# A change to a kernel

A Trainium2 kernel in raw Bass. Each change is traced through the code before it is run; then its result is given, and at the end why.

## The inputs

From the reference program:

~~~python
D_MODEL = 1024
BATCH = 1
SEQ = 1024
DEPTH = 1
D_RNN = 512
N_RNN_BLOCKS = 8
RNN_BLOCK = D_RNN // N_RNN_BLOCKS
CONV_WIDTH = 4
LRU_C = 8.0
N_HEADS = 8
HEAD_DIM = 64
D_ATTN = N_HEADS * HEAD_DIM
N_IDX_HEADS = 8
IDX_DIM = 64
MAX_TOPK = 256
Q_BLOCK = 128
D_MIX = D_RNN + D_ATTN
SPLITS = (D_RNN, D_RNN, D_ATTN, HEAD_DIM, HEAD_DIM, D_ATTN, N_IDX_HEADS * IDX_DIM, IDX_DIM, N_IDX_HEADS)
D_IN = sum(SPLITS)
EPS = 1e-6
kernel_name = "hymba_rglru_dsa_adaln_block"
_drawn_inputs = setup_inputs
def setup_inputs(seed: int = 0) -> dict:
    key = jax.random.key(seed)
    ks = jax.random.split(key, 16)
    f32 = jnp.float32
    x = jax.random.normal(ks[0], (BATCH, SEQ, D_MODEL), f32)
    c = jax.random.normal(ks[1], (BATCH, D_MODEL), f32)
    norm_g = 1.0 + 0.02 * jax.random.normal(ks[2], (DEPTH, D_MODEL), f32)
    ada_w = jax.random.normal(ks[3], (DEPTH, D_MODEL, 3 * D_MODEL), f32) * (0.5 * D_MODEL ** -0.5)
    ada_b = 0.02 * jax.random.normal(ks[4], (DEPTH, 3 * D_MODEL), f32)
    w_in = jax.random.normal(ks[5], (DEPTH, D_MODEL, D_IN), f32) * (D_MODEL ** -0.5)
    conv_w = jax.random.normal(ks[6], (DEPTH, CONV_WIDTH, D_RNN), f32) * (CONV_WIDTH ** -0.5)
    conv_b = 0.02 * jax.random.normal(ks[7], (DEPTH, D_RNN), f32)
    lru_wx = jax.random.normal(ks[8], (DEPTH, N_RNN_BLOCKS, RNN_BLOCK, RNN_BLOCK), f32) * (RNN_BLOCK ** -0.5)
    lru_bx = 0.02 * jax.random.normal(ks[9], (DEPTH, D_RNN), f32)
    lru_wa = jax.random.normal(ks[10], (DEPTH, N_RNN_BLOCKS, RNN_BLOCK, RNN_BLOCK), f32) * (RNN_BLOCK ** -0.5)
    lru_ba = 0.02 * jax.random.normal(ks[11], (DEPTH, D_RNN), f32)
    a_c = jax.random.uniform(ks[12], (DEPTH, D_RNN), f32, 0.9, 0.999)
    a0 = a_c ** (1.0 / LRU_C)
    lru_a = jnp.log(a0) - jnp.log1p(-a0)
    w_out = jax.random.normal(ks[13], (DEPTH, D_MIX, D_MODEL), f32) * (D_MIX ** -0.5)
    final_g = 1.0 + 0.02 * jax.random.normal(ks[14], (D_MODEL,), f32)
    return {"x": x, "c": c, "norm_g": norm_g, "ada_w": ada_w, "ada_b": ada_b, "w_in": w_in,
            "conv_w": conv_w, "conv_b": conv_b, "lru_wx": lru_wx, "lru_bx": lru_bx,
            "lru_wa": lru_wa, "lru_ba": lru_ba, "lru_a": lru_a, "w_out": w_out, "final_g": final_g}
def setup_inputs(seed=0):
    import zlib
    import numpy as np
    out = dict(_drawn_inputs(seed))
    spreads = {}
    factors = {'norm_g': 8.0, 'conv_b': 3.405, 'lru_bx': 39.484, 'lru_ba': 41.867, 'final_g': 8.875}
    for name, (base, spread) in spreads.items():
        noise = np.random.default_rng([zlib.crc32(name.encode()), seed]).standard_normal(out[name].shape)
        drawn = base * np.exp(spread * noise) if base else spread * noise
        out[name] = __import__('jax').numpy.asarray(drawn.astype(out[name].dtype))
    for name, factor in factors.items():
        out[name] = (out[name] * factor).astype(out[name].dtype)
    return out
~~~

## The kernel

This version passes the check below. Parts that the changes do not touch are left out, as marked.

~~~python
from contextlib import ExitStack
import concourse.bass as bass
from concourse import mybir
F32 = mybir.dt.float32
F32R = mybir.dt.float32r
BF16 = mybir.dt.bfloat16
I32 = mybir.dt.int32
P = 128
S = 1024
D = 1024
KC = D // P
NT = S // P
HALF = 512
HD = 64
NH = 8
D_RNN = 512
CT = D_RNN // P
CONV = 4
LRU_C = 8.0
TOPK = 256
EPS = 1e-6
BIG = 3.0e38
MOD_GROUPS = [(0, 3), (3, KC)]
SEARCH_BITS = 31
UNROLL = 5
COL = dict(xr=0, gr=512, q=1024, kv=1536, ga=1664, qi=2176, kiwi=2688)
D_IN = 2760
TILES = [("kiwi", 0, 72)] + [("qi", p, P) for p in range(4)]
for _ct in range(CT):
    TILES += [("xr", _ct, P), ("gr", _ct, P)]
TILES += [("ga", _ct, P) for _ct in range(3)]
TILES += [("kv", 0, P), ("gate", 0, P)] + [("q", p, P) for p in range(4)] + [("ga", 3, P)]
NJ = len(TILES)
J = {(kind, n): j for j, (kind, n, _) in enumerate(TILES)}
SLAB = {}
for _j, (_kind, _n, _w) in enumerate(TILES):
    if _kind != "gate":
        SLAB[_j] = len(SLAB)
SLAB_TILE = {w: j for j, w in SLAB.items()}
NW = len(SLAB)
PICK = [2, 7, 6, 5, 4, 3]
EARLY = 2
ACT_COLS = (1, 2, 3)
EARLY_UNIT = 17
SEARCHES_PER_TILE = 4
UNITS = [(i, h) for a, b in ((7, 2), (6, 3), (5, 4)) for h in range(NH) for i in (a, b)]
def keys_of(i):
    return (i + 1) * P
SCORE_OFF = {i: sum(keys_of(t) for t in range(2, i)) for i in range(2, NT)}
BIAS_OFF = {i: sum(keys_of(t) for t in range(i)) for i in range(NT)}
RAW_KINDS = ("kiwi", "qi", "ga", "kv", "q")
RAW_USE = [j for j, t in enumerate(TILES) if t[0] in RAW_KINDS]
HALVES = [j for j in RAW_USE if TILES[j][0] != "ga"]
QS = [j for j in RAW_USE if TILES[j][0] in ("qi", "q")]
ATT = [1, 0, 7, 6, 5, 4, 3, 2]
LAG_T = 1
LAG_PV = LAG_T + 2
LAG_O = LAG_T + 3
LAG_Y = LAG_T + 10
LAG_OUT = LAG_T + 12
LAST_STEP = 64 + LAG_OUT
MASK_STEPS = {2 * n + 1: PICK.index(i) for n, i in enumerate(ATT[2:])}
OUT_START = 17
PIECES = {g: [2 * (g - OUT_START), 2 * (g - OUT_START) + 1] for g in range(OUT_START, 2 * OUT_START - LAG_OUT)}
PIECES.update({g: [g - LAG_OUT] for g in range(2 * OUT_START - LAG_OUT, LAST_STEP)})
LATE_TILE = J["ga", 2]
# ... lines 67 to 87 left out
RNN_STEPS = (5, 6, 7)
LAG = 0
LEAD = 8
OVERLAP = overlap_order()
SLOT = {}
# ... lines 93 to 98 left out
def pt_ring():
    uses = {}
    for g in range(LAST_STEP + 1):
        if g >= LAG_Y and (g - LAG_Y) % 8 == 0 and (g - LAG_Y) // 8 < NT:
            uses["Y", (g - LAG_Y) // 8, 0] = len(uses)
        if LAG_T <= g < 64 + LAG_T:
            i = ATT[(g - LAG_T) // 8]
            for b in range((keys_of(i) + HALF - 1) // HALF):
                uses["T", g - LAG_T, b] = len(uses)
    return uses
PT_USE = pt_ring()
def use_t(use):
    return sum(what == "T" and u < use for (what, n, b), u in PT_USE.items())
def last_t(g):
    return max(u for (what, n, b), u in PT_USE.items() if what == "T" and n == g)
PT_BY_USE = {u: key for key, u in PT_USE.items()}
def layer_kernel(nc, x, small, ada_w, ada_b, w_tiles, lru_wx, lru_wa, w_out, final_g, out):
    ALU = mybir.AluOpType
    ACT = mybir.ActivationFunctionType
    X = mybir.AxisListType.X
    with ExitStack() as ctx:
        def sem(name):
            return ctx.enter_context(nc.semaphore(name))
# ... lines 122 to 124 left out
        def region(size):
            at = free[0]
            free[0] += size
            assert free[0] <= end, (free[0], end)
            return at
        def sb(name, at, shape, dt=F32):
            t = nc.alloc_sbuf_tensor_at(name, shape, dt, offset=at)
            return t
        R_H = region(65536)
# ... lines 134 to 139 left out
        R_W = region(24576)
# ... lines 141 to 147 left out
        R_Q = region(32768)
# ... lines 149 to 151 left out
        R_K = region(8192)
        key_hi = sb("key_hi", R_K, [P, S], F32R)
        key_lo = sb("key_lo", R_K + 4096, [P, S], F32R)
        R_V = region(4096)
        lru_w = sb("lru_w", R_V, [P, 2, CT, P])
        v_pair = sb("v_pair", R_V, [P, NT, P], F32R)
        R_S = region(4 * sum(keys_of(i) for i in range(2, NT)))
# ... lines 159 to 163 left out
        R_B = region(2 * sum(keys_of(i) for i in range(NT)))
# ... lines 165 to 167 left out
        junk = {i: bias_sb[:, BIAS_OFF[i]:BIAS_OFF[i] + keys_of(i)] for i in range(NT)}
        R_R = region(12288)
# ... lines 170 to 175 left out
        x_res = [sb("x_res0", R_R, [P, D]), sb("x_res1", R_S, [P, D])]
        yr_hi = [sb(f"yr_hi{b}", R_S + 4096 + 2048 * b, [P, CT, P], F32R) for b in range(2)]
        pv_sb = [sb(f"pv{b}", R_R + 4096 + 1024 * b, [P, 2, P]) for b in range(2)]
        o_sb = sb("o_sb", R_R + 6144, [P, NH * HD])
        prob_late = sb("prob_late", R_S + 12288, [P, S])
        sq_junk = sb("sq_junk", R_S + 16384, [P, HALF], BF16)[:, :]
        at = (R_R + 8192, R_S + 8192)
        ya_hi = [sb(f"ya_hi{b}", at[b], [P, 4, P], F32R) for b in range(2)]
        ya_raw = [sb(f"ya_raw{b}", at[b] + 2048, [P, 4, P]) for b in range(2)]
        ya_lo = [sb(f"ya_lo{b}", at[b] + 2048, [P, 4, P], F32R) for b in range(2)]
        R_YR = region(16384)
        R_GA = region(16384)
        xt = sb("xt", R_YR, [P, KC, S])
        yr = sb("yr", R_YR, [P, CT, S])
        yr_lo = sb("yr_lo", R_YR, [P, CT, S], F32R)
        ga = sb("ga", R_GA, [P, 4, S])
        R_G = region(4096)
        rnn = {}
        for n, name in enumerate(("gr", "xc", "th")):
            rnn[name] = sb("rnn_" + name, R_GA + 4096 * n, [P, S])
        xp = sb("xp", R_GA + 12288, [P, S + CONV - 1])
        tg = xp[:, CONV - 1:]
        for n, name in enumerate(("gx", "a", "s")):
            rnn[name] = sb("rnn_" + name, R_R + 4096 * n, [P, S])
        gate_bc = sb("gate_bc", R_G, [P, D])
# ... lines 201 to 207 left out
        def tiny(n, dt=F32):
            used[0] += n
            assert used[0] <= 224
            t = tinies[:, used[0] - n:used[0]]
            return t if dt == F32 else t.bitcast(dt)
# ... lines 213 to 222 left out
        neg_thr = poly[:, 0:6]
        w_idx = tiny(NT * NH)
        nK = tiny(6)
        cnt = tiny(6)
        thr = tiny(6)
        cand = tiny(6)
        sign = tiny(6)
        pick = tiny(6)
        bit = tiny(6, I32)
        negmax = tiny(3)
        rsum = tiny(NH * 2)
        rinv = tiny(2)
        ssq = tiny(4)
        psum = [ctx.enter_context(nc.psum_tensor(f"bank{b}", [P, HALF], F32)) for b in range(8)]
        proj_ps = [nc_pair for nc_pair in ((0, 1), (2, 3))]
        small_in = sem("small_in")
        x_in = [sem(f"x_in{t}") for t in range(NT)]
        ada_in = [sem(f"ada_in{k}") for k in range(KC)]
        w_in_s = [sem(f"w_in{b}") for b in range(2)]
        lru_in = sem("lru_in")
        ident_ok = sem("ident_ok")
        consts_ok = sem("consts_ok")
        pad_ok = sem("pad_ok")
        sq_ok = sem("sq_ok")
        rstd_ok = sem("rstd_ok")
        pool_c = sem("pool_c")
        dve_c = sem("dve_c")
        act_c = sem("act_c")
        xn_ok = sem("xn_ok")
        xt_ps = sem("xt_ps")
        xt_act = sem("xt_act")
        tanh_c = sem("tanh_c")
        c_ok = sem("c_ok")
        mod_ps = sem("mod_ps")
        acc_ok = sem("acc_ok")
        h_full = sem("h_full")
        h_hi_ok = sem("h_hi_ok")
# ... lines 260 to 272 left out
        stacked = sem("stacked")
# ... lines 274 to 277 left out
        summed = sem("summed")
        masked = sem("masked")
# ... lines 280 to 282 left out
        rnn_dve = sem("rnn_dve")
# ... lines 284 to 287 left out
        sign_ok = sem("sign_ok")
        signed = sem("signed")
        cand_e = sem("cand_e")
        count_e = sem("count_e")
        counted_e = sem("counted_e")
        cand_a = sem("cand_a")
# ... lines 294 to 311 left out
        att_ps = sem("att_ps")
        att_min = sem("att_min")
        exp_ok = sem("exp_ok")
        t_ps = sem("t_ps")
        t_hi = sem("t_hi")
        t_lo = sem("t_lo")
        pv_ps = sem("pv_ps")
        pv_ok = sem("pv_ok")
        fold_ps = sem("fold_ps")
        rinv_ok = sem("rinv_ok")
        o_ok = sem("o_ok")
        ya_mul = sem("ya_mul")
        ya_hi_ok = sem("ya_hi_ok")
        ya_ok = sem("ya_ok")
        out_ps = sem("out_ps")
        x1_ok = sem("x1_ok")
        xres_in = [sem(f"xres_in{b}") for b in range(2)]
        sq1_ok = sem("sq1_ok")
        rstd1_ok = sem("rstd1_ok")
# ... lines 331 to 334 left out
        def bank(b, w=HALF):
            return psum[b][:, 0:w]
        def prob_of(g):
            return (prob[0], prob[1], prob_late if g >= 16 else prob_early)[g % 3]
        def f32(ap):
            return ap.bitcast(F32)
        block = ctx.enter_context(nc.Block())
        @block.sync
        def _(sp):
            def load_slab(w):
                kind, n, width = TILES[SLAB_TILE[w]]
                c0 = COL[kind] + n * P
                if w >= 2:
                    sp.wait_ge(w_split, w - 1)
                src = w_tiles[:, KC * c0:KC * (c0 + width)].rearrange("p (k c) -> p k c", k=KC)
                sp.dma_start(w_raw[w % 2][:, :, 0:width], src).then_inc(w_in_s[w % 2], 16)
# ... lines 351 to 364 left out
            for j in range(NJ):
# ... lines 366 to 375 left out
                if kind in ("qi", "q"):
                    sp.wait_ge(halves_ok, halves)
                    e, o = 2 * n, 2 * n + 1
                    for dst, src in ((qs[0:64, e, :], half_hi[0:64, :]), (qs[64:128, e, :], half_lo[0:64, :]),
                                     (qs[64:128, o, :], half_hi[64:128, :]), (qs[0:64, o, :], half_lo[64:128, :])):
                        sp.dma_start(f32(dst), f32(src)).then_inc(stacked, 16)
                if kind == "ga" and n == 1:
                    sp.wait_ge(slot_done, len(SLOT))
                    sp.dma_start(ada_g[:, :, :], ada_w[:, 2 * D:3 * D].rearrange("(k p) n -> p k n", p=P)
                                 ).then_inc(adag_in, 16)
                    sp.wait_ge(rnn_done, CT)
                    sp.dma_start(gate_b[:, :], ada_b[2 * D:3 * D].rearrange("(a d) -> a d", a=1)
                                 .partition_broadcast(P)).then_inc(gateb_in, 16)
# ... lines 389 to 392 left out
            sp.dma_start(fg_bc[:, :], final_g.rearrange("(a d) -> a d", a=1).partition_broadcast(P)).then_inc(fg_in, 16)
            sp.wait_ge(bias_ok, len(PICK))
            for ti in range(2):
                sp.dma_start(x_res[ti][:, :], x[ATT[ti] * P:(ATT[ti] + 1) * P, :]).then_inc(xres_in[ti], 16)
# ... lines 397 to 411 left out
        def _(pool):
            chained = [0]
            def link(ins):
                chained[0] += 1
                ins.then_inc(pool_c, 1)
                pool.wait_ge(pool_c, chained[0])
            link(nc.gpsimd.memset(ident[:, :], 0.0))
            nc.gpsimd.affine_select(out=ident[:, :], in_=ident[:, :], compare_op=ALU.not_equal, fill=1.0, base=0,
# ... lines 420 to 424 left out
            for t in range(NT):
                pool.wait_ge(sq_ok, t + 1)
                link(nc.gpsimd.tensor_scalar(ss[:, t:t + 1], ss[:, t:t + 1], 1.0 / D, EPS, ALU.mult, ALU.add))
                nc.gpsimd.tensor_tensor(rstd[:, t:t + 1], ss[:, t:t + 1], n_half[:, :], ALU.pow).then_inc(rstd_ok, 1)
            def split_slab(w):
                pool.wait_ge(w_in_s[w % 2], 16 * (w // 2 + 1))
                width = TILES[SLAB_TILE[w]][2]
                if w >= 2:
                    pool.wait_ge(proj_done, SLAB_TILE[w - 2] + 1)
                src, hi, lo = (t[w % 2][:, :, 0:width] for t in (w_raw, w_hi, w_lo))
                link(nc.gpsimd.tensor_scalar(hi, src, 1.0, None, ALU.mult))
                nc.gpsimd.tensor_tensor(lo, src, f32(hi), ALU.subtract).then_inc(w_split, 1)
            def causal(i):
                d = score_sb[:, SCORE_OFF[i] + i * P:SCORE_OFF[i] + keys_of(i)]
                nc.gpsimd.affine_select(out=d, in_=d, compare_op=ALU.is_ge, fill=-BIG, base=0,
                                        pattern=[[-1, P]], channel_multiplier=1).then_inc(masked, 1)
            split_slab(0)
            split_slab(1)
            stacks = 0
            for j in range(NJ):
                kind, n, width = TILES[j]
                if (kind, n) == ("gr", 1):
                    pool.wait_ge(summed, 2 * NH)
                    for i in PICK[:EARLY]:
                        causal(i)
                if j in SLAB and SLAB[j] + 2 < NW:
                    split_slab(SLAB[j] + 2)
                if kind == "gr":
                    gx, xc, gr = (rnn[name][:, :] for name in ("gx", "xc", "gr"))
                    pool.wait_ge(slot_free, SLOT["gates", n, 0] + 1)
                    nc.gpsimd.tensor_tensor(gx, gx, xc, ALU.mult).then_inc(rnn_pool, 1)
                    pool.wait_ge(act_rnn, 4 * n + 1)
                    nc.gpsimd.tensor_tensor(gr, gr, tg, ALU.mult).then_inc(rnn_pool, 1)
                if (kind, n) in [("xr", ct) for ct in range(1, CT)] + [("ga", 0)]:
                    ct = J[kind, n] // 2 - J["xr", 0] // 2 - 1
                    th, sq = rnn["th"][:, :], rnn["s"][:, :]
                    pool.wait_ge(rnn_dve, 3 * ct + 1)
                    nc.gpsimd.tensor_scalar(th, th, -1.0, 1.0, ALU.mult, ALU.add).then_inc(rnn_pool, 1)
                    pool.wait_ge(rnn_dve, 3 * ct + 2)
                    pool.wait_ge(rnn_pool, 4 * ct + 2)
                    nc.gpsimd.tensor_tensor(sq, sq, rnn["gx"][:, :], ALU.mult).then_inc(rnn_pool, 1)
                    pool.wait_ge(rnn_dve, 3 * ct + 3)
                    nc.gpsimd.tensor_tensor(yr[:, ct, :], yr[:, ct, :], rnn["gr"][:, :], ALU.mult).then_inc(rnn_done, 1)
                if (kind, n) == ("ga", 0):
                    pool.wait_ge(summed, len(UNITS))
                    for i in PICK[EARLY:]:
                        causal(i)
                    for i in (0, 1):
                        b = bias_sb[:, BIAS_OFF[i]:BIAS_OFF[i] + keys_of(i)]
                        link(nc.gpsimd.memset(b, 0.0))
                        nc.gpsimd.affine_select(out=b, in_=b, compare_op=ALU.is_ge, fill=BIG, base=i * P,
                                                pattern=[[-1, keys_of(i)]], channel_multiplier=1).then_inc(bias01_ok, 1)
                if kind in RAW_KINDS:
                    pool.wait_ge(evac_done, j + 1)
                if kind in ("kiwi", "kv"):
                    if kind == "kv":
                        pool.wait_ge(slot_done, len(SLOT))
                    nc.gpsimd.tensor_tensor(key_lo[0:64, :], raw[0:64, :], f32(key_hi[0:64, :]), ALU.subtract).then_inc(halves_ok, 1)
                    if kind == "kv":
                        pool.wait_ge(v_evac, 1)
                        nc.gpsimd.tensor_tensor(v_pair[:, :, HD:P], v_raw[:, :, :], f32(v_pair[:, :, 0:HD]), ALU.subtract).then_inc(v_ok, 1)
                if kind in ("qi", "q"):
                    pool.wait_ge(stacked, 64 * stacks)
                    if kind == "q" and n == 0:
                        pool.wait_ge(v_ok, 1)
                    stacks += 1
                    nc.gpsimd.tensor_tensor(half_lo[:, :], raw[:, :], f32(half_hi[:, :]), ALU.subtract).then_inc(halves_ok, 1)
                if kind == "ga":
                    link(nc.gpsimd.tensor_scalar(raw[:, :], raw[:, :], 0.5, 0.5, ALU.mult, ALU.add))
                    nc.gpsimd.tensor_tensor(ga[:, n, :], ga[:, n, :], raw[:, :], ALU.mult).then_inc(ga_ok, 1)
                if kind == "gate":
                    pool.wait_ge(evac_done, j + 1)
                    pool.wait_ge(gateb_in, 16)
                    nc.gpsimd.tensor_tensor(gate_bc[:, :], gate_bc[:, :], gate_b[:, :], ALU.add).then_inc(gate_ok, 1)
            for m in range(KC):
                pool.wait_ge(wo_hi_ok, m + 1)
                nc.gpsimd.tensor_tensor(wo_lo[:, m, :], wo_raw[:, m, :], f32(wo_hi[:, m, :]), ALU.subtract).then_inc(wo_ok, 1)
            def split_yr(ti):
                i = ATT[ti]
                pool.wait_ge(yr_hi_ok, ti + 1)
                t = slice(i * P, (i + 1) * P)
                nc.gpsimd.tensor_tensor(yr_lo[:, :, t], yr[:, :, t], f32(yr_hi[ti % 2][:, :, :]), ALU.subtract).then_inc(yr_ok, 1)
            split_yr(0)
            split_yr(1)
            pool.wait_ge(fg_in, 16)
            for ti in range(NT):
                if ti + 2 < NT:
                    split_yr(ti + 2)
                pool.wait_ge(sq1_ok, 2 * (ti + 1))
                link(nc.gpsimd.tensor_tensor(ssq[:, 2:3], ssq[:, 0:1], ssq[:, 1:2], ALU.add))
                link(nc.gpsimd.tensor_scalar(ssq[:, 2:3], ssq[:, 2:3], 1.0 / D, EPS, ALU.mult, ALU.add))
                nc.gpsimd.tensor_tensor(ssq[:, 3:4], ssq[:, 2:3], n_half[:, :], ALU.pow).then_inc(rstd1_ok, 1)
                if ti < NT - 1:
                    pool.wait_ge(scaled, ti + 1)
                    nc.gpsimd.tensor_tensor(x_res[ti % 2][:, :], x_res[ti % 2][:, :], fg_bc[:, :], ALU.mult).then_inc(fin_ok, 1)
        @block.scalar
        def _(act):
# ... lines 522 to 537 left out
            def evacuate(j, parts=(0, 1)):
                kind, n, width = TILES[j]
                act.wait_ge(proj_done, j + 1)
                b0, b1 = proj_ps[j % 2]
                if kind in RAW_KINDS:
                    r = RAW_USE.index(j)
                    if r:
                        last = RAW_USE[r - 1]
                        if TILES[last][0] == "ga":
                            act.wait_ge(ga_ok, TILES[last][1] + 1)
                        else:
                            act.wait_ge(halves_ok, HALVES.index(last) + 1)
                    if kind == "qi" and n == 0:
                        act.wait_ge(wi_ps, 1)
                    if kind == "q" and n == 0:
                        act.wait_ge(v_ps, 1)
                        act.wait_ge(gate_ok, 1)
                if kind == "xr" and n:
                    act.wait_ge(conv_ok, CONV * n)
                    act.wait_ge(rnn_pool, 4 * n - 2)
                if kind == "gr" and n:
                    act.wait_ge(rnn_done, n)
                if kind in ("ga", "gate") and n == 0:
                    act.wait_ge(rnn_done, CT)
                if kind == "kv":
                    act.wait_ge(slot_done, len(SLOT))
                if kind in ("qi", "q"):
                    act.wait_ge(stacked, 64 * QS.index(j))
                dst, off = {"xr": (xp, CONV - 1), "gr": (rnn["gr"], 0), "gate": (gate_bc, 0)}.get(kind, (raw, 0))
                for part in parts:
                    src = psum[(b0, b1)[part]]
                    t = slice(part * HALF, (part + 1) * HALF)
                    if kind == "kv":
                        nc.scalar.activation(key_hi[0:64, t], src[0:64, :], ACT.Copy, scale=-1.0)
                        nc.scalar.activation(raw[0:64, t], src[0:64, :], ACT.Copy, scale=-1.0)
                        ins = nc.scalar.activation(raw[64:128, t], src[64:128, :], ACT.Copy)
                    elif kind == "ga":
                        nc.scalar.activation(ga[:, n, t], src[:, :], ACT.Copy)
                        ins = nc.scalar.activation(raw[:, t], src[:, :], ACT.Tanh, scale=0.5)
                    else:
                        if kind == "kiwi":
                            nc.scalar.activation(key_hi[0:64, t], src[0:64, :], ACT.Copy)
                        if kind in ("qi", "q"):
                            nc.scalar.activation(half_hi[:, t], src[:, :], ACT.Copy)
                        ins = nc.scalar.activation(dst[0:width, off + part * HALF:off + (part + 1) * HALF], src[0:width, :], ACT.Copy)
                if parts[-1] == 1:
                    ins.then_inc(evac_done, 1)
            evacuate(0)
            act.wait_ge(wi_ps, 1)
            nc.scalar.activation(w_idx[:, :], psum[4][:, 0:NT * NH], ACT.Copy, scale=NH ** -0.5).then_inc(wi_ok, 1)
            for j in range(1, J["xr", 0]):
                evacuate(j)
            def take_sign(c):
                i = PICK[c]
                sc = score_sb[:, SCORE_OFF[i]:SCORE_OFF[i] + keys_of(i)]
                act.wait_ge(sign_ok, 1 if c < EARLY else 2)
                nc.scalar.activation(sc, sc, ACT.Copy, scale=sign[:, c:c + 1]).then_inc(signed, 1)
            def sum_signs(c, to):
                i = PICK[c]
                return nc.scalar.activation(to, score_sb[:, SCORE_OFF[i]:SCORE_OFF[i] + keys_of(i)], ACT.Sign,
                                            bias=cand[:, c:c + 1], scale=-1.0, accum_out=cnt[:, c:c + 1])
            def early_search(e):
                act.wait_ge(cand_e, e + 1)
                if e == 0:
                    act.wait_ge(signed, 1)
                sum_signs(1, junk_early[PICK[1]]).then_inc(count_e, 1)
            relus = 0
            for o in OVERLAP:
                if o[0] == "kstep" and o[2] == KC - 1 and TILES[o[1]][0] != "ga":
                    evacuate(o[1])
                if o[0] == "idx":
                    i, h = UNITS[o[1]]
                    slot = SLOT[o]
                    n = keys_of(i)
                    act.wait_ge(slot_done, slot + 1)
                    if relus >= 2:
                        act.wait_ge(summed, relus - 1)
                    dst = relu_sb[relus % 2]
                    for c in range(0, n, HALF):
                        w = min(HALF, n - c)
                        ins = nc.scalar.activation(dst[:, c:c + w], psum[4 + 2 * (slot % 2) + c // HALF][:, 0:w], ACT.Relu, scale=HD ** -0.5)
                    ins.then_inc(slot_free, 1)
                    relus += 1
                    if o[1] == EARLY_UNIT + 1:
                        take_sign(1)
                    if o[1] > EARLY_UNIT:
                        early_search(o[1] - EARLY_UNIT - 1)
                if o[0] == "gates":
                    ct = o[1]
                    if ct == 0:
                        act.wait_ge(stacked, 16 * 16)
                    else:
                        act.wait_ge(rnn_pool, 4 * ct)
                    for g in (0, 1):
                        slot = SLOT[o + (g,)]
                        act.wait_ge(slot_done, slot + 1)
                        dst = rnn["gx"] if g == 0 else rnn["a"]
                        for c in range(2):
                            ins = nc.scalar.activation(dst[:, c * HALF:(c + 1) * HALF], bank(4 + 2 * (slot % 2) + c), ACT.Sigmoid,
                                                       bias=sm[:, 52 + 4 * g + ct:53 + 4 * g + ct])
                        ins.then_inc(slot_free, 1)
                if o[0] == "silu":
                    act.wait_ge(conv_ok, CONV * (o[1] + 1))
                    nc.scalar.activation(tg, rnn["gr"][:, :], ACT.Sigmoid).then_inc(act_rnn, 1)
                if o[0] == "decay":
                    ct = o[1]
                    act.wait_ge(slot_free, SLOT["gates", ct, 1] + 1)
                    act.wait_ge(rnn_dve, 3 * ct)
                    nc.scalar.activation(rnn["th"][:, :], rnn["a"][:, :], ACT.Tanh, scale=cst[:, 12 + ct:13 + ct]).then_inc(act_rnn, 1)
                    act.wait_ge(act_rnn, 4 * ct + 2)
                    nc.scalar.activation(rnn["a"][:, :], rnn["a"][:, :], ACT.Exp, scale=cst[:, 8 + ct:9 + ct]).then_inc(act_rnn, 1)
                if o[0] == "root":
                    nc.scalar.activation(rnn["s"][:, :], rnn["th"][:, :], ACT.Sqrt).then_inc(act_rnn, 1)
            for e in range(len(UNITS) - EARLY_UNIT - 1, SEARCH_BITS):
                early_search(e)
            def search(n):
                act.wait_ge(cand_a, n + 1)
                sum_signs(2, junk[PICK[2]]).then_inc(count_a, 1)
                act.wait_ge(cand_b, n + 1)
                sum_signs(3, junk[PICK[3]]).then_inc(count_b, 1)
            searches = 0
            for j in range(J["gr", CT - 1] + 1, NJ):
                if j < LATE_TILE - 1:
                    evacuate(j)
                    continue
                if j == LATE_TILE - 1:
                    take_sign(2)
                    take_sign(3)
                    act.wait_ge(signed, 3)
                for n in range(SEARCHES_PER_TILE if j >= LATE_TILE else 1):
                    if searches < SEARCH_BITS:
                        search(searches)
                        searches += 1
                    if n == 0 and TILES[j][:2] == ("q", 0):
                        act.wait_ge(v_ps, 1)
                        nc.scalar.activation(v_raw[:, :, :], psum[6][:, :].rearrange("p (c d) -> p c d", d=HD), ACT.Copy)
                        nc.scalar.activation(v_pair[:, :, 0:HD], psum[6][:, :].rearrange("p (c d) -> p c d", d=HD), ACT.Copy).then_inc(v_evac, 1)
# ... lines 675 to 679 left out
            def compare(place):
                c = MASK_STEPS[sorted(MASK_STEPS)[place]]
                i = PICK[c]
                n = keys_of(i)
                t = bias_sb[:, BIAS_OFF[i]:BIAS_OFF[i] + n]
                nc.scalar.activation(t, score_sb[:, SCORE_OFF[i]:SCORE_OFF[i] + n], ACT.Sign, bias=neg_thr[:, c:c + 1],
                                     scale=sign[:, c:c + 1]).then_inc(compared, 1)
                act.wait_ge(compared, place + 1)
                nc.scalar.activation(above[i][:, :], t, ACT.Relu, accum_out=cnt[:, c:c + 1]).then_inc(above_ok, 1)
            act.wait_ge(thr_ok, 2)
            compare(0)
            def yr_half(ti):
                i = ATT[ti]
                if ti >= 2:
                    act.wait_ge(out_ps, 2 * (ti - 1))
                nc.scalar.activation(yr_hi[ti % 2][:, :, :], yr[:, :, i * P:(i + 1) * P], ACT.Copy).then_inc(yr_hi_ok, 1)
            masks = 0
            for g in range(LAST_STEP + 1):
# ... lines 698 to 728 left out
                if g - 1 in MASK_STEPS:
# ... lines 730 to 734 left out
                    if masks == len(PICK):
                        act.wait_ge(bias_ok, masks)
                        act.wait_ge(rnn_done, CT)
                        yr_half(0)
                        yr_half(1)
# ... lines 740 to 759 left out
        def _(dve):
            chained = [0]
            def link(ins):
                chained[0] += 1
                ins.then_inc(dve_c, 1)
                dve.wait_ge(dve_c, chained[0])
# ... lines 766 to 790 left out
            for k in range(KC):
                dve.wait_ge(ada_in[k], 16)
                for n, (g0, g1) in enumerate(MOD_GROUPS):
# ... lines 794 to 797 left out
                    else:
                        dve.wait_ge(acc_ok, len(MOD_GROUPS) * (k - 1) + n + 1)
                        nc.vector.scalar_tensor_tensor(v_acc, v_ada, c_act[:, k:k + 1], v_acc, ALU.mult, ALU.add).then_inc(acc_ok, 1)
            dve.wait_ge(xt_act, 2 * KC)
# ... lines 802 to 816 left out
            def cols(c, t):
                return t[:, c:c + 1]
            def scores(c):
                return score_sb[:, SCORE_OFF[PICK[c]]:SCORE_OFF[PICK[c]] + keys_of(PICK[c])]
            def prepare(a, b, to):
                dve.wait_ge(masked, b)
                for c in range(a, b):
                    ins = nc.vector.tensor_scalar(to[PICK[c]], scores(c), 0.0, -float(TOPK), ALU.is_ge, ALU.add, accum_out=cols(c, cnt))
                link(ins)
                link(nc.vector.tensor_scalar(pick[:, a:b], cnt[:, a:b], 0.0, None, ALU.is_ge))
                nc.vector.tensor_scalar(sign[:, a:b], pick[:, a:b], 2.0, -1.0, ALU.mult, ALU.add).then_inc(sign_ok, 1)
                for c in range(a, b):
                    n = keys_of(PICK[c])
                    ins = nc.vector.tensor_scalar(cols(c, nK), cols(c, pick), float(n - 2 * TOPK + 1), -float(n - TOPK + 1), ALU.mult, ALU.add)
                link(ins)
                for c in range(a, b):
                    if c in ACT_COLS:
                        nc.vector.tensor_scalar(cols(c, lim), cols(c, nK), 2.0, float(keys_of(PICK[c])), ALU.mult, ALU.add)
                nc.vector.memset(thr[:, a:b], 0.0)
                if a:
                    nc.vector.memset(bit[:, :], 1 << 30)
                nc.vector.memset(cand[:, a:b].bitcast(I32), 1 << 30).then_inc(cand_a if a else cand_e, 1)
                dve.wait_ge(sign_ok, 2 if a else 1)
                for c in range(a, b):
                    if c not in ACT_COLS:
                        ins = nc.vector.tensor_scalar(scores(c), scores(c), cols(c, sign), None, ALU.mult)
                if a:
                    ins.then_inc(cand_b, 1)
                    dve.wait_ge(cand_b, 1)
                else:
                    link(ins)
            def early_count(e):
                nc.vector.tensor_scalar(junk_early[PICK[0]], scores(0), cols(0, cand), cols(0, nK), ALU.is_ge, ALU.add,
                                        accum_out=cols(0, cnt)).then_inc(counted_e, 1)
            def early_update(e):
                dve.wait_ge(counted_e, e + 1)
                nc.vector.scalar_tensor_tensor(cols(0, cand), cols(0, cnt), 0.0, cols(0, cand), ALU.is_ge, ALU.mult)
                dve.wait_ge(count_e, e + 1)
                link(nc.vector.scalar_tensor_tensor(cols(1, cand), cols(1, cnt), cols(1, lim), cols(1, cand), ALU.is_le, ALU.mult))
                link(nc.vector.tensor_tensor(thr[:, 0:EARLY], thr[:, 0:EARLY], cand[:, 0:EARLY], ALU.max))
                if e < SEARCH_BITS - 1:
                    nc.vector.tensor_scalar(cand[:, 0:EARLY].bitcast(I32), thr[:, 0:EARLY].bitcast(I32), 1 << (SEARCH_BITS - 2 - e),
                                            None, ALU.bitwise_or).then_inc(cand_e, 1)
                    dve.wait_ge(cand_e, e + 2)
            dve.wait_ge(wi_ok, 1)
            sums = 0
            for o in OVERLAP:
                if o[0] == "conv":
                    ct, t = o[1:]
                    xc = rnn["xc"][:, :]
                    if t == 0:
# ... lines 868 to 870 left out
                        nc.vector.tensor_scalar(xc, xp[:, CONV - 1:CONV - 1 + S], sm[:, 35 + 4 * ct:36 + 4 * ct], sm[:, 48 + ct:49 + ct],
                                                ALU.mult, ALU.add).then_inc(conv_ok, 1)
                    else:
                        dve.wait_ge(conv_ok, CONV * ct + t)
                        nc.vector.scalar_tensor_tensor(xc, xp[:, t - 1:t - 1 + S], sm[:, 31 + 4 * ct + t:32 + 4 * ct + t], xc,
                                                       ALU.mult, ALU.add).then_inc(conv_ok, 1)
                if o[0] == "idx":
                    i, h = UNITS[o[1]]
                    n = keys_of(i)
                    e = o[1] - EARLY_UNIT - 1
                    if e == -1:
                        prepare(0, EARLY, junk_early)
                    if e > 0:
                        early_update(e - 1)
                    if e >= 0:
                        early_count(e)
                    dve.wait_ge(slot_free, SLOT[o] + 1)
                    dst = score_sb[:, SCORE_OFF[i]:SCORE_OFF[i] + n]
                    w = w_idx[:, i * NH + h:i * NH + h + 1]
                    src = relu_sb[sums % 2][:, 0:n]
                    if h == 0:
                        nc.vector.tensor_scalar(dst, src, w, 0.0, ALU.mult, ALU.add).then_inc(summed, 1)
                    else:
                        dve.wait_ge(summed, sums - 1)
                        nc.vector.scalar_tensor_tensor(dst, src, w, dst, ALU.mult, ALU.add).then_inc(summed, 1)
                    sums += 1
                if o[0] == "rnn":
                    ct, step = o[1:]
                    th, a, sq = (rnn[name][:, :] for name in ("th", "a", "s"))
                    if step == 0:
                        dve.wait_ge(act_rnn, 4 * ct + 4)
                        nc.vector.scalar_tensor_tensor(th, a, 1.0, th, ALU.add, ALU.mult).then_inc(rnn_dve, 1)
                    if step == 1:
                        nc.vector.scalar_tensor_tensor(sq, a, 1.0, sq, ALU.add, ALU.mult).then_inc(rnn_dve, 1)
                    if step == 2:
                        dve.wait_ge(rnn_pool, 4 * ct + 4)
                        nc.vector.tensor_tensor_scan(yr[:, ct, :], th, sq, 0.0, ALU.mult, ALU.add).then_inc(rnn_dve, 1)
            for e in range(len(UNITS) - EARLY_UNIT - 1, SEARCH_BITS):
                early_update(e - 1)
                early_count(e)
            early_update(SEARCH_BITS - 1)
            prepare(EARLY, len(PICK), junk)
            def search(it):
                first = ACT_COLS[-1] + 1
                def count(c):
                    nc.vector.tensor_scalar(junk[PICK[c]], scores(c), cols(c, cand), cols(c, nK), ALU.is_ge, ALU.add,
                                            accum_out=cols(c, cnt)).then_inc(counted, 1)
                nc.vector.tensor_scalar(bit[:, :], bit[:, :], 1, None, ALU.logical_shift_right).then_inc(narrowed, 1)
                count(first)
                dve.wait_ge(count_a, it + 1)
                nc.vector.scalar_tensor_tensor(cols(2, cand), cols(2, cnt), cols(2, lim), cols(2, cand), ALU.is_le, ALU.mult).then_inc(narrowed, 1)
                count(first + 1)
                dve.wait_ge(narrowed, it * 6 + 2)
                nc.vector.tensor_tensor(cols(2, thr), cols(2, thr), cols(2, cand), ALU.max).then_inc(narrowed, 1)
                dve.wait_ge(count_b, it + 1)
                nc.vector.scalar_tensor_tensor(cols(3, cand), cols(3, cnt), cols(3, lim), cols(3, cand), ALU.is_le, ALU.mult).then_inc(narrowed, 1)
                dve.wait_ge(narrowed, it * 6 + 3)
                nc.vector.tensor_tensor(cols(2, cand).bitcast(I32), cols(2, thr).bitcast(I32), cols(2, bit), ALU.bitwise_or).then_inc(cand_a, 1)
                dve.wait_ge(counted, it * 2 + 2)
                nc.vector.scalar_tensor_tensor(cand[:, first:], cnt[:, first:], 0.0, cand[:, first:], ALU.is_ge, ALU.mult).then_inc(narrowed, 1)
                dve.wait_ge(narrowed, it * 6 + 5)
                nc.vector.tensor_tensor(thr[:, 3:], thr[:, 3:], cand[:, 3:], ALU.max).then_inc(narrowed, 1)
                dve.wait_ge(narrowed, it * 6 + 6)
                nc.vector.tensor_tensor(cand[:, 3:].bitcast(I32), thr[:, 3:].bitcast(I32), bit[:, 3:], ALU.bitwise_or).then_inc(cand_b, 1)
                dve.wait_ge(cand_b, it + 2)
            search(0)
# ... lines 937 to 954 left out
            link(nc.vector.scalar_tensor_tensor(cand[:, act_cols], cnt[:, act_cols], 0.0, cand[:, act_cols], ALU.is_ge, ALU.mult))
            nc.vector.tensor_tensor(thr[:, act_cols], thr[:, act_cols], cand[:, act_cols], ALU.max).then_inc(thr_ok, 1)
            dve.wait_ge(thr_ok, 1)
            nc.vector.scalar_tensor_tensor(neg_thr, thr[:, :], -1.0, sign[:, :], ALU.mult, ALU.mult).then_inc(thr_ok, 1)
            def mask(c, place):
                i = PICK[c]
                n = keys_of(i)
                t = bias_sb[:, BIAS_OFF[i]:BIAS_OFF[i] + n]
                dve.wait_ge(compared, place + 1)
                nc.vector.tensor_scalar(tie[i][:, :], t, 0.0, None, ALU.is_equal)
                dve.wait_ge(above_ok, place + 1)
                link(nc.vector.tensor_scalar(cols(c, nK), cols(c, cnt), -1.0, float(TOPK), ALU.mult, ALU.add))
                link(nc.vector.tensor_tensor_scan(rank[:, 0:n], tie[i][:, :], tie[i][:, :], 0.0, ALU.add, ALU.max))
                link(nc.vector.scalar_tensor_tensor(tie[i][:, :], rank[:, 0:n], cols(c, nK), tie[i][:, :], ALU.is_le, ALU.mult))
                nc.vector.tensor_tensor(t, above[i][:, :], tie[i][:, :], ALU.add).then_inc(chosen, 1)
            dve.wait_ge(ga_ok, 4)
            dve.wait_ge(bias01_ok, 2)
            for g in range(LAST_STEP + 1):
                if g < 64:
                    i = ATT[g // 8]
                    n = keys_of(i)
                    if g == 16:
                        dve.wait_ge(bias_ok, len(PICK))
                    dve.wait_ge(att_ps, g + 1)
                    if g >= 3:
# ... lines 980 to 1013 left out
                if g >= LAG_Y and (g - LAG_Y) % 8 == 0 and (g - LAG_Y) // 8 < NT:
# ... lines 1015 to 1021 left out
                    if ti == 1:
                        dve.wait_ge(bias_ok, len(PICK))
                    nc.vector.tensor_tensor(ya_raw[ti % 2][:, :, :], psum[use % 2][:, :].rearrange("p (c q) -> p c q", q=P),
                                            ga[:, :, i * P:(i + 1) * P], ALU.mult).then_inc(ya_mul, 1)
# ... lines 1026 to 1058 left out
        def _(pe):
# ... lines 1060 to 1070 left out
            for g, (g0, g1) in enumerate(MOD_GROUPS):
                pe.wait_ge(acc_ok, len(MOD_GROUPS) * (KC - 1) + g + 1)
                for n in [*range(g0, g1), *range(KC + g0, KC + g1)]:
                    ins = nc.tensor.matmul(psum[7 - g][:, n:n + 1], acc[:, n * P:(n + 1) * P], ones[:, :], start=True, stop=True)
                ins.then_inc(mod_ps, 1)
            def kstep(j, k):
                kind, n, width = TILES[j]
                banks = proj_ps[j % 2]
                if k == 0:
                    if kind != "gate":
                        pe.wait_ge(w_split, SLAB[j] + 1)
                    else:
                        pe.wait_ge(adag_in, 16)
                    if j >= 2:
                        pe.wait_ge(evac_done, j - 1)
                if j == 0:
                    pe.wait_ge(h_hi_ok, k + 1)
                    pe.wait_ge(h_lo_ok, k + 1)
                if kind == "gate":
                    for half in range(2):
                        ins = nc.tensor.matmul(bank(banks[half]), c_act[:, k:k + 1].to_broadcast([P, P]), ada_g[:, k, half * HALF:(half + 1) * HALF],
                                               start=(k == 0), stop=(k == KC - 1))
                else:
                    b = SLAB[j] % 2
                    for p, (w, hh) in enumerate(((w_hi, h_hi), (w_hi, h_lo), (w_lo, h_hi))):
                        for half in range(2):
                            ins = nc.tensor.matmul(psum[banks[half]][0:width, :], w[b][:, k, 0:width], hh[:, k, half * HALF:(half + 1) * HALF],
                                                   start=(k == 0 and p == 0), stop=(k == KC - 1 and p == 2))
                if k == KC - 1:
                    ins.then_inc(proj_done, 1)
# ... lines 1101 to 1108 left out
            pe.wait_ge(evac_done, 1)
            for t in range(NT):
                ins = nc.tensor.transpose(psum[4][:, t * NH:(t + 1) * NH], raw[64:72, t * P:(t + 1) * P], ident[64:72, 64:72])
            ins.then_inc(wi_ps, 1)
            for k in range(3, KC):
                kstep(2, k)
            for j in range(3, J["xr", 0]):
                for k in range(KC):
                    kstep(j, k)
            pe_waited = [0]
            for o in OVERLAP:
                if o[0] == "kstep":
                    kstep(o[1], o[2])
                if o[0] == "idx":
                    i, h = UNITS[o[1]]
                    slot = SLOT[o]
                    if slot == 0:
                        pe.wait_ge(wi_ok, 1)
                        pe.wait_ge(keyi_dup, 32)
                    if o[1] < 2 * NH and o[1] % 4 == 0:
                        pe.wait_ge(stacked, 64 * (h // 2 + 1))
                    if slot >= 2:
                        pe.wait_ge(slot_free, slot - 1)
# ... lines 1132 to 1149 left out
            for j in range(LATE_TILE, NJ):
                for k in range(KC):
                    if TILES[j] == ("q", 0, P) and k == 2:
                        pe.wait_ge(evac_done, J["kv", 0] + 1)
                        pe.wait_ge(slot_free, len(SLOT))
                        for t in range(NT):
                            ins = nc.tensor.transpose(psum[6][:, t * HD:(t + 1) * HD], raw[64:128, t * P:(t + 1) * P], ident[64:128, 64:128])
                        ins.then_inc(v_ps, 1)
                    kstep(j, k)
            def wait_pt_free(use):
                what, n, _ = PT_BY_USE[use - 2]
                if what == "T":
                    pe.wait_ge(t_lo, use_t(use - 2) + 1)
                else:
                    pe.wait_ge(ya_mul, n + 1)
            pe.wait_ge(key_dup, 32)
            pe.wait_ge(stacked, 16 * 32)
            pe.wait_ge(v_ok, 1)
            pe.wait_ge(evac_done, NJ)
# ... lines 1169 to 1245 left out
def kernel(**inputs):
# ... lines 1247 to 1250 left out
    def cols(v):
        return v.reshape(-1, P).T
# ... lines 1253 to 1265 left out
    args = [nc.dram_tensor(f"in_{k}", v.shape, mybir.dt.from_np(v.dtype), kind="ExternalInput").ap() for k, v in arrays.items()]
    out = nc.dram_tensor("out", (S, D), F32, kind="ExternalOutput").ap()
# ... lines 1268 to 1271 left out
~~~

## The check

Each version is built for the chip and then run in the instruction-level simulator with its race detector on. The run must end, and the outputs must be finite and agree with the reference within bounds. A version can fail by a data race, a semaphore race, a deadlock, NaN or inf, wrong values, a read of memory that it has not written, or a refusal by the build. The simulator fills memory that was never written with NaN and refuses most reads of bytes that still belong to an earlier tile.

## Change 1, to the kernel above

~~~diff
--- before.py
+++ after.py
@@ -41,9 +41,11 @@
 PICK = [2, 7, 6, 5, 4, 3]
 EARLY = 2
 ACT_COLS = (1, 2, 3)
+MIDDLE = 4
+MIDDLE_UNIT = 35
 EARLY_UNIT = 17
 SEARCHES_PER_TILE = 4
-UNITS = [(i, h) for a, b in ((7, 2), (6, 3), (5, 4)) for h in range(NH) for i in (a, b)]
+UNITS = [(i, h) for a, b in ((7, 2), (6, 5), (4, 3)) for h in range(NH) for i in (a, b)]
 def keys_of(i):
     return (i + 1) * P
 SCORE_OFF = {i: sum(keys_of(t) for t in range(2, i)) for i in range(2, NT)}
@@ -188,6 +190,7 @@
         xt = sb("xt", R_YR, [P, KC, S])
         yr = sb("yr", R_YR, [P, CT, S])
         yr_lo = sb("yr_lo", R_YR, [P, CT, S], F32R)
+        junk_middle = sb("junk_middle", R_YR + 4096 * (CT - 1), [P, S], BF16)
         ga = sb("ga", R_GA, [P, 4, S])
         R_G = region(4096)
         rnn = {}
@@ -234,7 +237,7 @@
         rinv = tiny(2)
         ssq = tiny(4)
         psum = [ctx.enter_context(nc.psum_tensor(f"bank{b}", [P, HALF], F32)) for b in range(8)]
-        proj_ps = [nc_pair for nc_pair in ((0, 1), (2, 3))]
+        proj_ps = ((0, 1), (2, 3))
         small_in = sem("small_in")
         x_in = [sem(f"x_in{t}") for t in range(NT)]
         ada_in = [sem(f"ada_in{k}") for k in range(KC)]
@@ -247,7 +250,6 @@
         rstd_ok = sem("rstd_ok")
         pool_c = sem("pool_c")
         dve_c = sem("dve_c")
-        act_c = sem("act_c")
         xn_ok = sem("xn_ok")
         xt_ps = sem("xt_ps")
         xt_act = sem("xt_act")
@@ -318,7 +320,6 @@
         pv_ps = sem("pv_ps")
         pv_ok = sem("pv_ok")
         fold_ps = sem("fold_ps")
-        rinv_ok = sem("rinv_ok")
         o_ok = sem("o_ok")
         ya_mul = sem("ya_mul")
         ya_hi_ok = sem("ya_hi_ok")
@@ -447,6 +448,10 @@
                     pool.wait_ge(summed, 2 * NH)
                     for i in PICK[:EARLY]:
                         causal(i)
+                if (kind, n) == ("gr", 3):
+                    pool.wait_ge(summed, 4 * NH)
+                    for i in PICK[EARLY:MIDDLE]:
+                        causal(i)
                 if j in SLAB and SLAB[j] + 2 < NW:
                     split_slab(SLAB[j] + 2)
                 if kind == "gr":
@@ -467,7 +472,7 @@
                     nc.gpsimd.tensor_tensor(yr[:, ct, :], yr[:, ct, :], rnn["gr"][:, :], ALU.mult).then_inc(rnn_done, 1)
                 if (kind, n) == ("ga", 0):
                     pool.wait_ge(summed, len(UNITS))
-                    for i in PICK[EARLY:]:
+                    for i in PICK[MIDDLE:]:
                         causal(i)
                     for i in (0, 1):
                         b = bias_sb[:, BIAS_OFF[i]:BIAS_OFF[i] + keys_of(i)]
@@ -484,7 +489,8 @@
                         pool.wait_ge(v_evac, 1)
                         nc.gpsimd.tensor_tensor(v_pair[:, :, HD:P], v_raw[:, :, :], f32(v_pair[:, :, 0:HD]), ALU.subtract).then_inc(v_ok, 1)
                 if kind in ("qi", "q"):
-                    pool.wait_ge(stacked, 64 * stacks)
+                    if stacks:
+                        pool.wait_ge(stacked, 64 * stacks)
                     if kind == "q" and n == 0:
                         pool.wait_ge(v_ok, 1)
                     stacks += 1
@@ -561,7 +567,7 @@
                     act.wait_ge(rnn_done, CT)
                 if kind == "kv":
                     act.wait_ge(slot_done, len(SLOT))
-                if kind in ("qi", "q"):
+                if kind in ("qi", "q") and QS.index(j):
                     act.wait_ge(stacked, 64 * QS.index(j))
                 dst, off = {"xr": (xp, CONV - 1), "gr": (rnn["gr"], 0), "gate": (gate_bc, 0)}.get(kind, (raw, 0))
                 for part in parts:
@@ -620,6 +626,9 @@
                     relus += 1
                     if o[1] == EARLY_UNIT + 1:
                         take_sign(1)
+                    if o[1] == MIDDLE_UNIT + 1:
+                        take_sign(2)
+                        take_sign(3)
                     if o[1] > EARLY_UNIT:
                         early_search(o[1] - EARLY_UNIT - 1)
                 if o[0] == "gates":
@@ -642,7 +651,8 @@
                 if o[0] == "decay":
                     ct = o[1]
                     act.wait_ge(slot_free, SLOT["gates", ct, 1] + 1)
-                    act.wait_ge(rnn_dve, 3 * ct)
+                    if ct:
+                        act.wait_ge(rnn_dve, 3 * ct)
                     nc.scalar.activation(rnn["th"][:, :], rnn["a"][:, :], ACT.Tanh, scale=cst[:, 12 + ct:13 + ct]).then_inc(act_rnn, 1)
                     act.wait_ge(act_rnn, 4 * ct + 2)
                     nc.scalar.activation(rnn["a"][:, :], rnn["a"][:, :], ACT.Exp, scale=cst[:, 8 + ct:9 + ct]).then_inc(act_rnn, 1)
@@ -661,8 +671,6 @@
                     evacuate(j)
                     continue
                 if j == LATE_TILE - 1:
-                    take_sign(2)
-                    take_sign(3)
                     act.wait_ge(signed, 3)
                 for n in range(SEARCHES_PER_TILE if j >= LATE_TILE else 1):
                     if searches < SEARCH_BITS:
@@ -833,14 +841,18 @@
                     if c in ACT_COLS:
                         nc.vector.tensor_scalar(cols(c, lim), cols(c, nK), 2.0, float(keys_of(PICK[c])), ALU.mult, ALU.add)
                 nc.vector.memset(thr[:, a:b], 0.0)
-                if a:
+                if a == MIDDLE:
                     nc.vector.memset(bit[:, :], 1 << 30)
-                nc.vector.memset(cand[:, a:b].bitcast(I32), 1 << 30).then_inc(cand_a if a else cand_e, 1)
-                dve.wait_ge(sign_ok, 2 if a else 1)
+                ins = nc.vector.memset(cand[:, a:b].bitcast(I32), 1 << 30)
+                if a < MIDDLE:
+                    ins.then_inc(cand_a if a else cand_e, 1)
+                dve.wait_ge(sign_ok, 1 + (0, EARLY, MIDDLE).index(a))
+                if a == EARLY:
+                    return
                 for c in range(a, b):
                     if c not in ACT_COLS:
                         ins = nc.vector.tensor_scalar(scores(c), scores(c), cols(c, sign), None, ALU.mult)
-                if a:
+                if a == MIDDLE:
                     ins.then_inc(cand_b, 1)
                     dve.wait_ge(cand_b, 1)
                 else:
@@ -880,6 +892,8 @@
                     e = o[1] - EARLY_UNIT - 1
                     if e == -1:
                         prepare(0, EARLY, junk_early)
+                    if o[1] == MIDDLE_UNIT:
+                        prepare(EARLY, MIDDLE, {i: junk_middle[:, 0:keys_of(i)] for i in PICK[EARLY:MIDDLE]})
                     if e > 0:
                         early_update(e - 1)
                     if e >= 0:
@@ -909,7 +923,7 @@
                 early_update(e - 1)
                 early_count(e)
             early_update(SEARCH_BITS - 1)
-            prepare(EARLY, len(PICK), junk)
+            prepare(MIDDLE, len(PICK), junk)
             def search(it):
                 first = ACT_COLS[-1] + 1
                 def count(c):
@@ -1115,7 +1129,6 @@
             for j in range(3, J["xr", 0]):
                 for k in range(KC):
                     kstep(j, k)
-            pe_waited = [0]
             for o in OVERLAP:
                 if o[0] == "kstep":
                     kstep(o[1], o[2])
~~~

### Trace

1. The diff, hunk by hunk.
 - Constants: adds `MIDDLE = 4` and `MIDDLE_UNIT = 35`. `UNITS` pairs become (7,2), (6,5), (4,3).
 - `junk_middle`: BF16 `[P, S]` at `R_YR + 4096 * (CT - 1)`, that is, over `yr[:, 3, :]` and `xt[:, 3, :]`.
 - `proj_ps` becomes a tuple. `act_c`, `rinv_ok` and `pe_waited` are deleted.
 - Pool: `causal` for `PICK[2:4]` moves to tile `("gr", 3)` behind `summed >= 32`; `PICK[4:]` stays at `("ga", 0)`.
 - Waits for zero on `stacked` and `rnn_dve` become conditional.
 - ACT: `take_sign(2)` and `take_sign(3)` move to unit 36.
 - DVE: `prepare` is split into (0,2), (2,4) and (4,6); (2,4) runs at unit 35 with `junk_middle`. Touched: `cand_a`, `cand_b`, `sign_ok`, `masked`, `bit`.

2. Units. There are 48: 0 to 15 are tiles 7 and 2, 16 to 31 are 6 and 5, 32 to 47 are 4 and 3. `PICK[2:4]` is 6 and 5, whose last sum is unit 31. `summed >= 32` therefore covers both rows fully. DVE's rule `dve.wait_ge(summed, sums - 1)` covers the write two units back; the pairs still alternate, so unit 18 (tile 6, h=1) waits for 17 and covers unit 16. Width 768 or 896 still fits two banks per slot. Nothing breaks in the sums.

3. `masked` counts. Pool gives 2 at `gr 1`, 2 at `gr 3`, 2 at `ga 0`, in PICK order. `dve.wait_ge(masked, b)` asks for 2, 4, 6. While Pool masks tiles 6 and 5, DVE may be writing units 32 to 34, which belong to tiles 4 and 3 in other `SCORE_OFF` ranges. The counts and the bytes agree.

4. Can unit 35 on DVE block for ever? `masked >= 4` needs Pool at `gr 3`. Pool first passes `xr 3`, which needs `rnn_dve >= 9`: rnn step 2 of ct 2 on DVE must precede unit 35 in OVERLAP. It also needs `proj_done` for `xr 3`, so PE must have issued those ksteps. `overlap_order` is left out, so the position is not printed.
 What is printed: PE runs tiles from `LATE_TILE` (`ga 2`) separately, so OVERLAP appears to hold ten tiles, 80 ksteps, for 48 units. An even spread would put unit 35 near kstep 58, inside `gr 3`, after `xr 3` (48 to 55). The passing wait at unit 17 for `gr 1` falls near kstep 28, the same place one pattern earlier. No printed line shows a cycle.

5. The other direction: Pool waits at `gr 3` for `summed >= 32` before `split_slab` of `ga 1`. Units to 31 need PE, ACT and DVE. Would any of them need Pool's later work first? The slab for `ga 0` is split at `xr 3`, before this wait; `ga 1` needs the later split, but unit 31 would lie near kstep 52. `rnn_pool` 13 and 14 serve ct 3 only. No loop is visible here.

6. ACT at unit 36: `take_sign(2)` waits `sign_ok >= 2`. DVE raises that at unit 35, before its `early_update(16)`, and `early_update(16)` needs `count_e >= 17`, given by ACT's `early_search(16)` at unit 34. ACT's relu at unit 36 needs `summed >= 35`, units 0 to 34. All are earlier, so ACT and DVE do not hold each other.

7. `sign_ok` and `signed`. DVE waits `1 + (0, EARLY, MIDDLE).index(a)`, giving 1, 2, 3. `take_sign` waits 1 for c=1 and 2 for c=2 and 3; the second increment covers columns 2 and 3. ACT's in-place multiply of `score_sb` follows DVE's reading of the same rows, which precede `sign_ok` on DVE behind a `link`. `signed` reaches 3, and `act.wait_ge(signed, 3)` at `LATE_TILE - 1` still guards the first `search`. Only ACT increments it.

8. `cand_a` and `cand_b`. `prepare(2,4)` increments `cand_a` with the memset of `cand[:, 2:4]`; `prepare(4,6)` does not. So `cand_a` is 1 before `search(0)`, as ACT's `cand_a >= 1` expects. `cand_b` is raised once, by the last score multiply of c=5, and DVE waits for it. Within (4,6), `ins` is the cand memset first and then the multiply, since 4 and 5 are outside `ACT_COLS`; the wait covers `bit`, `thr`, `cand` and the scores. For (2,4), `thr` and `lim` are written before the incremented memset on DVE's strict FIFO, and their next DVE use follows `count_a`, itself behind `cand_a`. `bit` is now set only at a=4, before its first use in `search(0)`.

9. Does returning early at a == EARLY skip needed work? The skipped loop acts only on columns outside `ACT_COLS`; 2 and 3 are inside. With this branch `ins` is not needed. Nothing is lost.

10. `junk_middle`, previous owner. `xt` readers feed `h_hi` and `h_lo`. DVE waited `wi_ok`, which follows `evacuate(0)`, which follows `proj_done` for j=0, whose ksteps wait for `h_hi_ok` and `h_lo_ok` up to `k + 1`. All of `xt` is consumed by then.

11. `junk_middle`, next owner. `yr[:, 3, :]` is written by the DVE scan of ct 3, which waits `rnn_pool >= 16`; Pool reaches that at `ga 0`, after masking tiles 6 and 5. That alone does not order unit 35 before the scan; DVE program order does. If the scan came first, the junk would overwrite real values. The scan needs gates of ct 3, taken after tile `gr 3`, so by the estimate of step 4 it falls after unit 35. Pool's `yr` writes before `ga 0` touch ct 0 to 2 only. Bytes 0 to 1791 of the slot are used, within 2048.

12. Tiles 6 and 5 both write `junk_middle[:, 0:...]` with no wait between. Is this a race? The two are consecutive on DVE, and the Trainium skill's PSUM page calls the VectorE queue strict FIFO; the VectorE page's stale measurement concerns reads after writes. Nothing reads the junk, and the later `link(ins)` covers both before any other writer. Whether the detector counts an unread overwrite on one in-order engine is not stated, so some risk stays. The output is BF16 in SBUF with `accum_out`, the operand form used in the other two `prepare` calls.

13. Deletions. `act_c` and `rinv_ok` have no printed use; the left-out lines cannot be checked. `pe_waited` likewise. The removed waits were for zero and are satisfied at once: `64 * 0`, `3 * 0`. `proj_ps[j % 2]` indexes a tuple equally well.

14. Column traffic at unit 35. `prepare(2,4)` writes `cnt`, `pick`, `sign`, `nK`, `cand`, `thr` in columns 2 and 3, while ACT's early search uses `cand[:, 1]` and `cnt[:, 1]`. ACT's later `cnt[:, 2]` write waits `cand_a`, after DVE's reading of `cnt[:, 2:4]`. The columns are disjoint or ordered.

15. Weighing. No certain fault appears. The riskiest new access is `junk_middle` over `yr[:, 3, :]`, closed by DVE order ahead of the ct 3 scan, as far as the printed lines tell. The remaining doubts are the place of unit 35 in the unseen order (a deadlock if too early) and the unread overwrite of step 12. The forecast is that the version passes.

Verdict before the run: it passes the check (chance of passing: 78 in 100).

### Result

The version failed with a data race.

~~~text
RaceCondition: Single-core race (core 0)
WRITE(junk_middle_121) without proper synchronization with prior op WRITE(junk_middle_121) which is DVE instruction #220, but this WRITE is only synchronized with DVE instructions through #217.
Prior Instruction I-2433 : DVE TensorScalarPtr wait:S[masked]>=4 out=[dt.bfloat16@junk_middle_121_set:[[1024, 128], [1, 896]], dt.float32@tinies_137_set+147:[[224, 128], [1, 1]]] in=[dt.float32@score_sb_80_set+2304:[[4224, 128], [1, 896]], 0, -256] op0=AluOpType.is_ge reverse0=False op1=AluOpType.add reverse1=False apply_transpose=False is_tensor_scalar_addr=False is_scalar_tensor_tensor=False is_tensor_tensor_scan=False negate_second_output=False 
Current Instruction I-2434 : DVE TensorScalarPtr out=[dt.bfloat16@junk_middle_121_set:[[1024, 128], [1, 768]], dt.float32@tinies_137_set+148:[[224, 128], [1, 1]]] in=[dt.float32@score_sb_80_set+1536:[[4224, 128], [1, 768]], 0, -256] op0=AluOpType.is_ge reverse0=False op1=AluOpType.add reverse1=False apply_transpose=False is_tensor_scalar_addr=False is_scalar_tensor_tensor=False is_tensor_tensor_scan=False negate_second_output=False  update:S[dve_c]++1
~~~

## Trying a fix

Step 12 raised this fault and let it through. I-2433 (#220) writes columns 0 to 895 of `junk_middle` for tile 6; I-2434 writes 0 to 767 for tile 5, while DVE is synchronized only through #217. Disjoint bytes remove the overlap without another wait.

~~~diff
--- before.py
+++ after.py
@@ -191,5 +191,5 @@
         yr = sb("yr", R_YR, [P, CT, S])
         yr_lo = sb("yr_lo", R_YR, [P, CT, S], F32R)
-        junk_middle = sb("junk_middle", R_YR + 4096 * (CT - 1), [P, S], BF16)
+        junk_middle = sb("junk_middle", R_YR + 4096 * (CT - 1), [P, MIDDLE - EARLY, S], BF16)
         ga = sb("ga", R_GA, [P, 4, S])
         R_G = region(4096)
@@ -894,5 +894,5 @@
                         prepare(0, EARLY, junk_early)
                     if o[1] == MIDDLE_UNIT:
-                        prepare(EARLY, MIDDLE, {i: junk_middle[:, 0:keys_of(i)] for i in PICK[EARLY:MIDDLE]})
+                        prepare(EARLY, MIDDLE, {i: junk_middle[:, n_mid, 0:keys_of(i)] for n_mid, i in enumerate(PICK[EARLY:MIDDLE])})
                     if e > 0:
                         early_update(e - 1)
~~~

Each tile gets its own 2048-byte half, so the writes no longer overlap. Two halves fill exactly the 4096 bytes of `yr[:, 3, :]`, ending at the end of `R_YR`. The second half newly covers `xt[:, 3, 512:]`, whose readers precede `wi_ok`. The ct 3 scan likely still follows unit 35, and the later `link` covers both writes. A fault beyond this point in the moved signs or counts could still show, but the recounted semaphores agree. Chance of passing: 85 in 100.

The patched version passed the check.

The pass confirms that separate halves end the reported overlap, and that the larger buffer and the moved signs and counts raise nothing else in the simulator; it was not run on a chip. The patch cures the fault with no added wait and gives up no part of the change. The forecast's places for the ct 3 scan and the readers of `xt[:, 3, 512:]` rest on left-out lines.

## Why change 1 failed

The rule: program order on DVE does not order two overlapping writes for the detector; a wait or an explicit drain must. Its first part comes from the message itself. In the passing kernel the same loop in `prepare` handled tiles 6 and 5 safely without a wait, because `junk` gave each tile its own range, starting at `BIAS_OFF[i]`.

On a chip nothing printed reads the junk, and `cnt` goes to separate columns, so either order of these two writes leaves the results alone. By the code only the checker objects; not run on a chip.

The trace in hindsight. Step 12 asked the right question but kept only "some risk", on this ground: "The two are consecutive on DVE, and the Trainium skill's PSUM page calls the VectorE queue strict FIFO". Queue order was taken as enough in place of a wait, and "Nothing reads the junk" as an excuse for a write over a write. The code shows the habit that was missed: `early_count` reuses its junk only after `early_update` has waited `counted_e`, and `junk` gives each tile a separate range.

Step 12 also leaned on "the operand form used in the other two `prepare` calls". A matching operand form says nothing of a shared destination.

Step 8 also cites "DVE's strict FIFO" but holds: it names the semaphore chain from `cand_a` to `count_a`, which stands between the writes of `thr` and `lim` and their next use. Steps 4 and 11 estimate positions in an unseen order; the patched version keeps that placement, and the simulator raised no fault there. Step 11's "DVE program order does" and step 15's "closed by DVE order" make the same slip as step 12: program order says which write comes first, but for the detector a wait must separate the junk from the ct 3 scan, and `link(ins)` after the two junk writes is one. Step 15 also ranked that access above the overwrite of step 12 and forecast a pass.

To carry over. When a change gives a loop of DVE instructions a scratch output, compute each trip's byte range: for this check overlapping writes need between them a semaphore wait that covers the earlier one or an explicit drain, even when the data is never read.
